# Start-up of the trunk kernel: memory-norm gain loaded and turned on its own, memory operands split in pairs, remaining vectors and the memory rstd row moved behind the first key/value unit

A Trainium2 kernel in raw Bass, reviewed for correctness before it was run.

## The reference

~~~python
import jax, jax.numpy as jnp
from jax import lax
import numpy as np
D_MODEL = 1024
BATCH = 1
SEQ = 512
DEPTH = 2
N_MIXERS = 2
MEM_LEN = 256
EPS = 1e-6
HG_HEADS = 8
HG_DIM = D_MODEL // HG_HEADS
HG_WIDTH = HG_HEADS * HG_DIM
HG_CHUNK = 64
GM_CHUNK = 128
GM_GROUPS = 8
GM_WIDTH = 2 * D_MODEL
GM_GROUP_DIM = GM_WIDTH // GM_GROUPS
XA_HEADS = 4
XA_DIM = D_MODEL // XA_HEADS
XA_WIDTH = XA_HEADS * XA_DIM
D_FF = 2816
N_HGRN = (DEPTH + 1) // 2
N_GMLP = DEPTH // 2
HG_IN = 4 * HG_WIDTH + XA_WIDTH
GM_IN = 2 * GM_WIDTH + XA_WIDTH
kernel_name = "hybrid_hgrn2_gmlp_memory_macaron"
def rmsnorm(x, g):
    xf = x.astype(jnp.float32)
    y = xf * lax.rsqrt(jnp.mean(xf * xf, axis=-1, keepdims=True) + EPS)
    return (y * g.astype(jnp.float32)).astype(x.dtype)
def layernorm(x, g, b):
    xf = x.astype(jnp.float32)
    mu = jnp.mean(xf, axis=-1, keepdims=True)
    xc = xf - mu
    y = xc * lax.rsqrt(jnp.mean(xc * xc, axis=-1, keepdims=True) + EPS)
    return (y * g.astype(jnp.float32) + b.astype(jnp.float32)).astype(x.dtype)
def swiglu_ffn(h, w_in, w_out):
    gate, up = jnp.split(h @ w_in, 2, axis=-1)
    return (jax.nn.silu(gate) * up) @ w_out
def memory_attention(zq, mem_k, mem_v):
    B, T, _ = zq.shape
    q = zq.reshape(B, T, XA_HEADS, XA_DIM)
    s = jnp.einsum('bthd,bmhd->bhtm', q, mem_k).astype(jnp.float32) * (XA_DIM ** -0.5)
    p = jax.nn.softmax(s, axis=-1).astype(mem_v.dtype)
    o = jnp.einsum('bhtm,bmhd->bthd', p, mem_v)
    return o.reshape(B, T, XA_WIDTH)
def hgrn2_recurrence(q, k, v, log_f):
    B, T, H, Dk = q.shape
    Dv = v.shape[-1]
    n = T // HG_CHUNK
    def to_chunks(a):
        return a.reshape(B, n, HG_CHUNK, H, a.shape[-1]).transpose(1, 0, 3, 2, 4)
    qc, kc, vc, lc = to_chunks(q), to_chunks(k), to_chunks(v), to_chunks(log_f)
    causal = jnp.tril(jnp.ones((HG_CHUNK, HG_CHUNK), dtype=bool))
    def step(S, inp):
        qn, kn, vn, ln = inp
        b = jnp.cumsum(ln, axis=2)
        b_last = b[:, :, -1:, :]
        q_dec = qn * jnp.exp(b)
        k_inv = kn * jnp.exp(-b)
        a = jnp.einsum('bhtk,bhsk->bhts', q_dec, k_inv)
        a = jnp.where(causal, a, 0.0)
        o = jnp.einsum('bhts,bhsv->bhtv', a, vn) + jnp.einsum('bhtk,bhkv->bhtv', q_dec, S)
        S_new = jnp.exp(b_last[:, :, 0, :])[..., None] * S + jnp.einsum(
            'bhsk,bhsv->bhkv', kn * jnp.exp(b_last - b), vn)
        return S_new, o
    S0 = jnp.zeros((B, H, Dk, Dv), jnp.float32)
    _, o = lax.scan(step, S0, (qc, kc, vc, lc))
    return o.transpose(1, 0, 3, 2, 4).reshape(B, T, H, Dv)
def hgrn2_mixer(zq, zf, zi, zg, lb, gnorm_g):
    B, T, _ = zq.shape
    shp = (B, T, HG_HEADS, HG_DIM)
    q = jax.nn.silu(zq.astype(jnp.float32)).reshape(shp)
    lbh = lb.astype(jnp.float32).reshape(HG_HEADS, HG_DIM)
    f = lbh + (1.0 - lbh) * jax.nn.sigmoid(zf.astype(jnp.float32).reshape(shp))
    k = 1.0 - f
    v = zi.astype(jnp.float32).reshape(shp)
    o = hgrn2_recurrence(q, k, v, jnp.log(f))
    o = rmsnorm(o, gnorm_g) * jax.nn.silu(zg.astype(jnp.float32).reshape(shp))
    return o.reshape(B, T, HG_WIDTH).astype(zq.dtype)
def chunked_spatial_gating(zu, zv, ln_g, ln_b, w_s, b_s):
    B, T, _ = zu.shape
    n = T // GM_CHUNK
    u = jax.nn.gelu(zu, approximate=False)
    v = layernorm(jax.nn.gelu(zv, approximate=False), ln_g, ln_b)
    vc = v.reshape(B, n, GM_CHUNK, GM_GROUPS, GM_GROUP_DIM)
    causal = jnp.tril(jnp.ones((GM_CHUNK, GM_CHUNK), dtype=bool))
    w = jnp.where(causal[None], w_s, 0.0).astype(v.dtype)
    mixed = jnp.einsum('gts,bnsgc->bntgc', w, vc) + b_s.T.astype(v.dtype)[None, None, :, :, None]
    return u * mixed.reshape(B, T, GM_WIDTH)
def setup_inputs(seed: int = 0) -> dict:
    key = jax.random.key(seed)
    ks = iter(jax.random.split(key, 32))
    def nrm(shape, scale):
        return jax.random.normal(next(ks), shape, jnp.float32) * scale
    def gain(shape):
        return 1.0 + nrm(shape, 0.05)
    return {
        "x": nrm((BATCH, SEQ, D_MODEL), 1.0),
        "mem": nrm((BATCH, MEM_LEN, D_MODEL), 1.0),
        "mem_norm": gain((D_MODEL,)),
        "lb_logits": nrm((DEPTH + 1, HG_WIDTH), 0.1),
        "ffn1_norm": gain((DEPTH, D_MODEL)),
        "ffn1_w_in": nrm((DEPTH, D_MODEL, 2 * D_FF), D_MODEL ** -0.5),
        "ffn1_w_out": nrm((DEPTH, D_FF, D_MODEL), D_FF ** -0.5),
        "mix_norm": gain((DEPTH, D_MODEL)),
        "mem_w_kv": nrm((DEPTH, D_MODEL, 2 * XA_WIDTH), D_MODEL ** -0.5),
        "hgrn_w_in": nrm((N_HGRN, D_MODEL, HG_IN), D_MODEL ** -0.5),
        "hgrn_gnorm": gain((N_HGRN, HG_DIM)),
        "hgrn_w_out": nrm((N_HGRN, HG_WIDTH + XA_WIDTH, D_MODEL), (HG_WIDTH + XA_WIDTH) ** -0.5),
        "gmlp_w_in": nrm((N_GMLP, D_MODEL, GM_IN), D_MODEL ** -0.5),
        "gmlp_ln_g": gain((N_GMLP, GM_WIDTH)),
        "gmlp_ln_b": nrm((N_GMLP, GM_WIDTH), 0.02),
        "gmlp_w_s": nrm((N_GMLP, GM_GROUPS, GM_CHUNK, GM_CHUNK), GM_CHUNK ** -0.5),
        "gmlp_b_s": 1.0 + nrm((N_GMLP, GM_GROUPS, GM_CHUNK), 0.1),
        "gmlp_w_out": nrm((N_GMLP, GM_WIDTH + XA_WIDTH, D_MODEL), (GM_WIDTH + XA_WIDTH) ** -0.5),
        "ffn2_norm": gain((DEPTH, D_MODEL)),
        "ffn2_w_in": nrm((DEPTH, D_MODEL, 2 * D_FF), D_MODEL ** -0.5),
        "ffn2_w_out": nrm((DEPTH, D_FF, D_MODEL), D_FF ** -0.5),
        "final_norm": gain((D_MODEL,)),
    }
def reference(x, mem, mem_norm, lb_logits, ffn1_norm, ffn1_w_in, ffn1_w_out, mix_norm, mem_w_kv,
              hgrn_w_in, hgrn_gnorm, hgrn_w_out, gmlp_w_in, gmlp_ln_g, gmlp_ln_b, gmlp_w_s, gmlp_b_s,
              gmlp_w_out, ffn2_norm, ffn2_w_in, ffn2_w_out, final_norm):
    B, T, _ = x.shape
    M = mem.shape[1]
    mem_n = rmsnorm(mem, mem_norm)
    lower_bounds = jnp.cumsum(jax.nn.softmax(lb_logits.astype(jnp.float32), axis=0), axis=0)
    for i in range(DEPTH):
        x = x + 0.5 * swiglu_ffn(rmsnorm(x, ffn1_norm[i]), ffn1_w_in[i], ffn1_w_out[i])
        h = rmsnorm(x, mix_norm[i])
        mk, mv = jnp.split(mem_n @ mem_w_kv[i], 2, axis=-1)
        mk = mk.reshape(B, M, XA_HEADS, XA_DIM)
        mv = mv.reshape(B, M, XA_HEADS, XA_DIM)
        j = i // N_MIXERS
        if i % N_MIXERS == 0:
            z = h @ hgrn_w_in[j]
            zq, zf, zi, zg, zx = jnp.split(z, [HG_WIDTH, 2 * HG_WIDTH, 3 * HG_WIDTH, 4 * HG_WIDTH], axis=-1)
            o_mix = hgrn2_mixer(zq, zf, zi, zg, lower_bounds[i], hgrn_gnorm[j])
            w_out = hgrn_w_out[j]
        else:
            z = h @ gmlp_w_in[j]
            zu, zv, zx = jnp.split(z, [GM_WIDTH, 2 * GM_WIDTH], axis=-1)
            o_mix = chunked_spatial_gating(zu, zv, gmlp_ln_g[j], gmlp_ln_b[j], gmlp_w_s[j], gmlp_b_s[j])
            w_out = gmlp_w_out[j]
        o_mem = memory_attention(zx, mk, mv)
        x = x + jnp.concatenate([o_mix, o_mem], axis=-1) @ w_out
        x = x + 0.5 * swiglu_ffn(rmsnorm(x, ffn2_norm[i]), ffn2_w_in[i], ffn2_w_out[i])
    return rmsnorm(x, final_norm)
_drawn_inputs = setup_inputs
def setup_inputs(seed=0):
    import zlib
    import numpy as np
    out = dict(_drawn_inputs(seed))
    spreads = {}
    factors = {'mem_norm': 8.0,
     'lb_logits': 49.357,
     'gmlp_ln_g': 18.53,
     'gmlp_ln_b': 46.871,
     'hgrn_gnorm': 5.54,
     'gmlp_b_s': 6.622,
     'ffn2_norm': 6.035}
    for name, (base, spread) in spreads.items():
        noise = np.random.default_rng([zlib.crc32(name.encode()), seed]).standard_normal(out[name].shape)
        drawn = base * np.exp(spread * noise) if base else spread * noise
        out[name] = __import__('jax').numpy.asarray(drawn.astype(out[name].dtype))
    for name, factor in factors.items():
        out[name] = (out[name] * factor).astype(out[name].dtype)
    return out
~~~

## The kernel before

This version passed the check below.

Parts that the change does not touch are left out, as marked.

~~~python
from contextlib import ExitStack
import numpy as np
import concourse.bass as bass
from concourse import mybir
from concourse.alu_op_type import AluOpType as ALU
F32 = mybir.dt.float32
F32R = mybir.dt.float32r
I32 = mybir.dt.int32
ACT = mybir.ActivationFunctionType
AX_X = mybir.AxisListType.X
P = 128
EPS = 1e-6
D = 1024
DB = D // P
T = 512
MEM = 256
MB = MEM // P
FF = 2816
FB = FF // P
HEADS = 8
CHUNK = 64
NCH = T // CHUNK
TB = T // P
GW = 2048
GB = GW // P
GROUPS = 8
XH = 4
XSCALE = 256 ** -0.5
KU = 8
LANES = 4
VECTORS = (("mem_norm", DB), ("ffn1_norm", 2 * DB), ("mix_norm", 2 * DB), ("ffn2_norm", 2 * DB),
           ("final_norm", DB), ("lb_logits", 3 * DB), ("hgrn_gnorm", 1), ("gmlp_ln_g", GB), ("gmlp_ln_b", GB))
ROWS = {}
# ... lines 34 to 37 left out
NROWS = _at
# ... lines 39 to 50 left out
def hybrid_trunk(nc, a, out):
# ... lines 52 to 58 left out
    LAST_QUAD = Phase.quad
# ... lines 60 to 66 left out
    OUT_ROWS = {"ffn_out": [(0, 0, 8), (8, 8, 8), (16, 16, FB - 16)],
                "hgrn_out": [(8, 16, 8), (0, 0, 8)],
                "gmlp_out": [(16, 16, 8), (0, 0, 8), (8, 8, 8)]}
    GAINS = [ROWS["ffn1_norm"], ROWS["mix_norm"], ROWS["ffn2_norm"],
             ROWS["ffn1_norm"] + DB, ROWS["mix_norm"] + DB, ROWS["ffn2_norm"] + DB, ROWS["final_norm"]]
    k_scratch = nc.dram_tensor("k_scratch", (32, P, MEM), F32).ap()
    v_scratch = nc.dram_tensor("v_scratch", (32, P, MEM), F32).ap()
    with ExitStack() as ctx:
        def sb(name, shape, dt=F32):
            return ctx.enter_context(nc.sbuf_tensor(name, shape, dt))
        sems = {}
        def sem(name):
            if name not in sems:
                sems[name] = ctx.enter_context(nc.semaphore(name))
            return sems[name]
        x = sb("x", [P, DB, T])
        with nc.sbuf_tensor("raw", [P, LANES, KU, P], F32) as raw:
# ... lines 84 to 96 left out
        with nc.sbuf_tensor("h_hi", [P, DB, T], F32R) as h_hi, nc.sbuf_tensor("h_lo", [P, DB, T], F32R) as h_lo:
# ... lines 98 to 100 left out
        with nc.sbuf_tensor("act_hi", [P, 24, T], F32R) as act_hi, nc.sbuf_tensor("act_lo", [P, 24, T], F32R) as act_lo:
            pass
        work = sb("work", [P, 48, T])
        acc = [ctx.enter_context(nc.psum_tensor(f"acc{i}", [P, T], F32)) for i in range(LANES)]
        mix = [ctx.enter_context(nc.psum_tensor(f"mix{i}", [P, T], F32)) for i in range(4)]
# ... lines 106 to 138 left out
        class Attention:
# ... lines 140 to 190 left out
            def vector(self, dve, s):
# ... lines 192 to 197 left out
                if s % 2 == 1 and s >= 3 and (s - 3) // 2 < XH:
# ... lines 199 to 204 left out
                    dve.wait_ge(sem("max_done"), 2 * (n + 1))
                    dve.tensor_scalar(neg, mx, -XSCALE, None, ALU.mult).then_inc(sem("neg_max_ready"), 1)
                    dve.wait_ge(sem("exp_done"), TB * (n + 1))
                    dve.reciprocal(inv, tot).then_inc(sem("inv_ready"), 1)
# ... lines 209 to 212 left out
                if s % 2 == 1 and s >= 5 and (s - 5) // 2 < XH:
                    h = (s - 5) // 2
                    n = XH * self.layer + h
                    for dv in range(2):
                        b = 16 + 2 * h + dv
                        dve.wait_ge(sem("o_mem_hi"), 2 * n + dv + 1)
                        dve.tensor_tensor(act_lo[:, b, :], mix[2 + dv][:], f32(act_hi[:, b, :]),
                                          ALU.subtract).then_inc(sem("o_mem_lo"), 1)
            def scalar(self, act, s):
                if s % 2 == 1 and s >= 5 and (s - 5) // 2 < XH:
# ... lines 223 to 225 left out
                    for dv in range(2):
                        act.activation(act_hi[:, 16 + 2 * h + dv, :], mix[2 + dv][:],
                                       ACT.Copy).then_inc(sem("o_mem_hi"), 1)
                if s % 2 == 1 and s >= 3 and (s - 3) // 2 < XH:
                    h = (s - 3) // 2
# ... lines 231 to 238 left out
                if s % 2 == 0 and s >= 4 and (s - 4) // 2 < XH:
# ... lines 240 to 244 left out
                    for mb in range(MB):
                        act.activation(self.pT[:, mb, :], mix[2 + mb][:], ACT.Copy).then_inc(sem("pT_ready"), 1)
        class Hgrn:
            def __init__(self, phase):
# ... lines 249 to 307 left out
            def vector(self, dve, h, j, own, mixer, finish):
                n = h - 1
                if j == 0:
                    if mixer:
                        dve.wait_ge(sem("khat_ready"), n + 1)
                        dve.wait_ge(unit_done, self.unit_of(h, 0))
                        dve.tensor_tensor(tmp[:, 2, :], acc[3][:], rstd[:], ALU.mult).then_inc(acc_read, 1)
                    if finish:
                        dve.wait_ge(sem("o_rstd"), n)
                        dve.scalar_tensor_tensor(tmp[:, 5, :], mix[1][:], vecs[:, ROWS["hgrn_gnorm"]:ROWS["hgrn_gnorm"] + 1],
                                                 tmp[:, 5, :], ALU.mult, ALU.mult).then_inc(sem("o_scaled"), 1)
                    if own:
                        dve.wait_ge(unit_done, self.unit_of(h, 1))
                        dve.tensor_tensor(tmp[:, 0, :], acc[0][:], rstd[:], ALU.mult).then_inc(acc_read, 1)
                    if mixer:
                        dve.wait_ge(sem("a_done"), n + 1)
# ... lines 324 to 327 left out
                    if finish:
                        dve.wait_ge(sem("o_hi"), n)
                        dve.tensor_tensor(act_lo[:, h - 2, :], tmp[:, 4, :], f32(act_hi[:, h - 2, :]),
                                          ALU.subtract).then_inc(sem("o_lo"), 1)
                if j == 1 and own:
                    dve.wait_ge(sem("q_den"), h + 1)
                    dve.reciprocal(tmp[:, 1, :], tmp[:, 1, :]).then_inc(sem("q_sig"), 1)
                if j == 2:
                    if own:
                        dve.wait_ge(unit_done, self.unit_of(h, 2))
                        if mixer:
                            dve.wait_ge(sem("g_ready"), n + 1)
                        dve.tensor_tensor(tmp[:, 2, :], acc[1][:], rstd[:], ALU.mult).then_inc(acc_read, 1)
                    if mixer:
                        dve.wait_ge(sem("kv_done"), n + 1)
# ... lines 343 to 358 left out
                if j == 3 and own:
                    dve.wait_ge(unit_done, self.unit_of(h, 3))
                    dve.tensor_tensor(self.vT, acc[2][:], rstd[:], ALU.mult).then_inc(acc_read, 1)
                    dve.wait_ge(sem("logf_ready"), h + 1)
                    dve.tensor_tensor_scan(self.b, self.restart, tmp[:, 2, :], 0.0, ALU.mult,
# ... lines 364 to 366 left out
                    dve.tensor_tensor(tmp[:, 2, :].rearrange("p (c t) -> p c t", t=CHUNK),
                                      b3[:, :, CHUNK - 1:CHUNK].to_broadcast([P, NCH, CHUNK]), b3,
                                      ALU.subtract).then_inc(sem("rest_ready"), 1)
                    dve.wait_ge(sem("eb_ready"), h + 1)
                    dve.tensor_copy(self.decay.rearrange("p (c o) -> p c o", o=1),
                                    self.eb.rearrange("p (c t) -> p c t", t=CHUNK)[:, :, CHUNK - 1:CHUNK]).then_inc(sem("decay_ready"), 1)
            def scalar(self, act, h, j, own, mixer, finish):
                n = h - 1
                g_at = self.ph.g0 + 2 * XH + LANES * h
                if j == 0:
# ... lines 377 to 388 left out
                    if mixer:
                        act.wait_ge(sem("v_turned"), n + 1)
                        act.activation(self.v_t, mix[3][:], ACT.Copy).then_inc(sem("v_t_ready"), 1)
                        act.wait_ge(sem("khat_turned"), n + 1)
                        act.activation(self.khat_t, mix[0][:], ACT.Copy).then_inc(sem("khat_t_ready"), 1)
                    if finish:
                        act.wait_ge(sem("o_gated"), n)
                        act.activation(act_hi[:, h - 2, :], tmp[:, 4, :], ACT.Copy).then_inc(sem("o_hi"), 1)
                if j == 2 and own:
                    act.wait_ge(acc_read, g_at + 2)
# ... lines 399 to 413 left out
            def pool(self, pool, h, j, own, mixer, finish):
                n = h - 1
                if j == 0:
                    if mixer:
                        pool.wait_ge(sem("g_exp"), n + 1)
                        stand_alone(pool)
                        pool.tensor_scalar(tmp[:, 3, :], tmp[:, 3, :], 1.0, None, ALU.add).then_inc(sem("g_den"), 1)
                    if finish:
                        pool.wait_ge(sem("g_ready"), n)
                        pool.wait_ge(sem("o_scaled"), n)
                        pool.tensor_tensor(tmp[:, 4, :], tmp[:, 5, :], self.sg, ALU.mult).then_inc(sem("o_gated"), 1)
                    if own:
                        pool.wait_ge(sem("q_exp"), h + 1)
                        stand_alone(pool)
                        pool.tensor_scalar(tmp[:, 1, :], tmp[:, 1, :], 1.0, None, ALU.add).then_inc(sem("q_den"), 1)
                    if mixer:
                        pool.wait_ge(sem("g_sig"), n + 1)
# ... lines 431 to 436 left out
                if j == 2 and own:
                    pool.wait_ge(sem("f_exp"), h + 1)
                    stand_alone(pool)
                    pool.tensor_scalar(tmp[:, 3, :], tmp[:, 3, :], 1.0, None, ALU.add).then_inc(sem("f_den"), 1)
                    pool.wait_ge(sem("f_ready"), h + 1)
                    stand_alone(pool)
# ... lines 443 to 454 left out
        class Gmlp:
# ... lines 456 to 503 left out
            def v_vector(self, dve, it, j, first=False):
                c = LANES * it + j
                if not (first and j == 0):
                    b = (j - 1) % 2
                    dve.wait_ge(unit_done, LANES * (self.ph.q0 + 2) + c)
                    if not first or j == 3:
                        dve.wait_ge(sem("v_blk_turned"), c - 2)
                    dve.tensor_tensor(tmp[:, b, :], acc[(j - 1) % LANES][:], rstd[:], ALU.mult).then_inc(acc_read, 1)
            def v_stats(self, dve, it, j):
                if j >= 2:
# ... lines 514 to 526 left out
            def v_scalar(self, act, it, j, first=False):
                c = LANES * it + j
                if not (first and j < 2):
                    act.wait_ge(sem("v_blk_turned"), c - 1)
                    act.activation(work[:, c - 2, :], mix[(j - 2) % 2][:], ACT.Copy).then_inc(sem("v_stored"), 1)
                if not (first and j < 1):
                    act.wait_ge(acc_read, self.ph.g0 + 2 * XH + c)
                    b = (j - 1) % 2
                    act.activation(tmp[:, b, :], tmp[:, b, :], ACT.Gelu).then_inc(sem("v_gelu"), 1)
            def u_vector(self, dve, it, j):
# ... lines 537 to 540 left out
                else:
                    dve.wait_ge(sem("v_blk_turned"), GB)
                dve.tensor_tensor(tmp[:, j % 2, :], acc[j][:], rstd[:], ALU.mult).then_inc(acc_read, 1)
            def u_scalar(self, act, it, j):
                c = LANES * it + j
# ... lines 546 to 566 left out
            def mix_vector(self, dve, bt, j):
# ... lines 568 to 582 left out
                dve.wait_ge(sem("mix_hi"), m + 1)
                dve.tensor_tensor(act_lo[:, m, :], t, f32(act_hi[:, m, :]), ALU.subtract).then_inc(sem("mix_lo"), 1)
            def mix_pool(self, pool, bt, j):
                m = LANES * bt + j
# ... lines 587 to 590 left out
            def mix_scalar(self, act, bt, j):
                m = LANES * bt + j
                act.wait_ge(sem("mix_prod"), m + 1)
                act.activation(act_hi[:, m, :], tmp[:, 4 + j % 2, :], ACT.Copy).then_inc(sem("mix_hi"), 1)
        v_stats_sb = sb("v_stats_sb", [P, TB, 4, 6])
        in_phases = [i for i, (kind, _) in enumerate(phases) if kind.endswith("_in")]
# ... lines 597 to 604 left out
        def _(sp):
            for mb in range(MB):
                sp.dma_start(mem_raw[:, mb, :], a["mem"][0, mb * P:(mb + 1) * P, :]).then_inc(sem(f"mem_loaded{mb}"), 16)
            def load(q, j, src, nkb=KU, fresh=False):
                if not fresh:
# ... lines 610 to 640 left out
                    w = gmlp_w[0]
                    for first_quad, quads, at in ((0, 2, 2 * GB), (2, 4, GB), (6, 4, 0)):
                        def body(it):
                            for j in range(LANES):
                                load(ph.q0 + first_quad + it, j, w[:, :, cols(at + LANES * it + j)])
                        loop(sp, 0, quads, body)
                else:
                    w = (ffn_w[n_ffn] if kind == "ffn_out" else hgrn_w if kind == "hgrn_out" else gmlp_w)[1]
                    rows = OUT_ROWS[kind]
                    def body(it):
                        for r, (w0, _, nkb) in enumerate(rows):
                            for g in range(LANES):
                                load(ph.q0 + len(rows) * it + r, g, w[:, w0:w0 + nkb, cols(LANES * it + g)], nkb)
                    loop(sp, 0, 2, body)
                    n_ffn += kind == "ffn_out"
            out_v = out[0].rearrange("(tb p) c -> p tb c", p=P)
            for tb in range(TB):
                sp.wait_ge(sem("rows_by_vector" if tb % 2 == 0 else "rows_by_scalar"), tb // 2 + 1)
                sp.dma_start(out_v[:, tb, :], out_rows[:, tb, :]).then_inc(sem("stored"), 16)
            sp.wait_ge(sem("stored"), 16 * TB)
        @block.tensor
        def _(pe):
            pe.wait_ge(sem("consts"), 4)
            for mb in range(MB):
                pe.wait_ge(sem(f"mem_loaded{mb}"), 16)
                for kb in range(DB):
                    m = pe.transpose(mix[kb // 2][:, (kb % 2) * MEM + mb * P:(kb % 2) * MEM + (mb + 1) * P],
                                     mem_raw[:, mb, kb * P:(kb + 1) * P], ident[:])
                    if mb == MB - 1 and kb % 2:
                        m.then_inc(sem("mem_turned"), 1)
            pe.wait_ge(sem("rows_loaded"), 16 * 9)
            pe.transpose(acc[2][:, 0:NROWS], vec_rows[0:NROWS, :], ident[0:NROWS, 0:NROWS]).then_inc(sem("vecs_turned"), 1)
            pe.wait_ge(sem("mem_rstd_wide"), MB)
            for mb in range(MB):
                m = pe.matmul(acc[3][:, mb * P:(mb + 1) * P], tmp[:, 5, mb * P:(mb + 1) * P], ident[:], start=True,
                              stop=True)
            m.then_inc(sem("mem_rstd_row"), 1)
            def turn_x(u):
                if u == 0:
                    pe.wait_ge(sem("x_loaded"), 16)
                if u >= 2:
                    pe.wait_ge(sem("x_ready"), u - 1)
                for tb in range(TB):
                    m = pe.transpose(mix[2 + u % 2][:, tb * P:(tb + 1) * P], x_raw[:, tb, u * P:(u + 1) * P], ident[:])
                m.then_inc(sem("x_turned"), 1)
            def unit(q, j, operands, bank, start, stop, each=None):
                pe.wait_ge(w_lo_ready, LANES * q + j + 1)
                last = len(operands) - 1
                for i, (hi, lo) in enumerate(operands):
                    if each:
                        each(i)
                    pe.matmul(bank, w_hi[:, j, i, :], hi, start=(start and i == 0), stop=False)
                    pe.matmul(bank, w_hi[:, j, i, :], lo, start=False, stop=False)
                    m = pe.matmul(bank, w_lo[:, j, i, :], hi, start=False, stop=(stop and i == last))
                m.then_inc(unit_done, 1)
            mem_parts = [(mem_hi[:, k, :], mem_lo[:, k, :]) for k in range(DB)]
            def kv_turn(q, j, first=False):
                n = LANES * q + j
                pe.wait_ge(acc_read, n + 1)
                if not (first and j < 2):
                    pe.wait_ge(sem("v_staged"), n - 1)
                for mb in range(MB):
                    m = pe.transpose(mix[j % 2][:, mb * P:(mb + 1) * P], tmp[:, j, mb * P:(mb + 1) * P], ident[:])
                m.then_inc(sem("kv_turned"), 1)
            def kv_body(it, first=False):
                for j in range(LANES):
                    if first and j == 0:
                        pe.wait_ge(sem("mem_lo_ready"), 1)
                    if first and j == 2:
                        pe.wait_ge(sem("vecs_ready"), 1)
                    if first and j == 3:
                        pe.wait_ge(sem("mem_rstd_ready"), 1)
                    if not first:
                        pe.wait_ge(acc_read, LANES * it + j - 3)
                    unit(it, j, mem_parts, acc[j][:, 0:MEM], True, True)
                    if j:
                        kv_turn(it, j - 1, first)
                    elif not first:
                        kv_turn(it - 1, 3)
                    if type(it) is int and it < 2:
                        turn_x(LANES * it + j)
            kv_body(0, first=True)
            kv_body(1)
            loop(pe, 2, 8, kv_body)
            kv_turn(7, 3)
            h_parts = [(h_hi[:, k, :], h_lo[:, k, :]) for k in range(DB)]
            def in_unit(ph, s, it, j, first=False):
                def each(i):
                    pe.wait_ge(h_lo_ready, DB * s + i + 1)
                pe.wait_ge(acc_read, ph.g0 + LANES * it + j - 3)
                unit(ph.q0 + it, j, h_parts, acc[j][:], True, True, each if first and j == 0 else None)
                if first and j == 0:
                    if s == 0:
                        pe.wait_ge(sem("v_staged"), 32)
                    pe.wait_ge(sq_sum_ready, DB * (s + 1))
                    pe.matmul(mix[3][:], ones[:], sq_sum, start=True, stop=True).then_inc(ss_done, 1)
            s = n_ffn = 0
            for i, (kind, ph) in enumerate(phases):
                if kind == "ffn_in":
                    def body(it, first=False):
                        for j in range(LANES):
                            in_unit(ph, s, it, j, first)
                    body(0, first=True)
                    loop(pe, 1, FB // 2, body)
                elif kind == "hgrn_in":
# ... lines 746 to 778 left out
                else:
                    rows = OUT_ROWS[kind]
                    def body(it, beside=None):
                        for r, (_, a0, nkb) in enumerate(rows):
                            parts = [(act_hi[:, a0 + k, :], act_lo[:, a0 + k, :]) for k in range(nkb)]
# ... lines 784 to 801 left out
                    def turn_out(it, g):
                        for gg in ([g - 1] if g else []) + ([g] if g == LANES - 1 else []):
                            m_ = LANES * it + gg
                            pe.wait_ge(xg_ready, DB * s + m_ + 1)
                            for tb in range(TB):
                                m = pe.transpose(mix[gg][:, tb * P:(tb + 1) * P], tmp[:, 4 + gg % 2, tb * P:(tb + 1) * P],
                                                 ident[:])
                            m.then_inc(sem("out_turned"), 1)
                    s += 1
                    if kind == "hgrn_out":
                        hg = mixes[i - 1][1]
                        body(0, beside=lambda g: hg.tensor(pe, HEADS, g, True))
                        body(1)
                    elif kind == "gmlp_out":
                        gm = mixes[i - 1][1]
                        body(0, beside=lambda g: gm.mix_tensor(pe, 3, g))
                        body(1)
                    else:
                        if s == len(in_phases):
                            body(0)
                            pe.wait_ge(sem("out_staged"), LANES)
                            body(1)
                        else:
                            loop(pe, 0, 2, body)
                        n_ffn += 1
                    continue
            pe.wait_ge(sq_sum_ready, DB * (s + 1))
            pe.wait_ge(acc_read, Phase.group)
            for tb in range(TB):
                m = pe.matmul(acc[0][:, tb:tb + 1], sq_sum[:, tb * P:(tb + 1) * P], ones[:, 0:1], start=True, stop=True)
            m.then_inc(ss_done, 1)
        @block.vector
        def _(dve):
            def lo(q, j, nkb=KU):
                dve.wait_ge(w_hi_ready, LANES * q + j + 1)
                dve.tensor_tensor(w_lo[:, j, 0:nkb], raw[:, j, 0:nkb], f32(w_hi[:, j, 0:nkb]), ALU.subtract).then_inc(w_lo_ready, 1)
            dve.wait_ge(sem("vecs_turned"), 1)
            dve.tensor_copy(vecs[:], acc[2][:, 0:NROWS]).then_inc(sem("vecs_ready"), 1)
            dve.wait_ge(sem("vecs_ready"), 1)
            for kb in range(DB):
                dve.wait_ge(sem("mem_turned"), kb // 2 + 1)
                g = ROWS["mem_norm"] + kb
                dve.tensor_scalar(mem_g[:, kb, :], mix[kb // 2][:, (kb % 2) * MEM:(kb % 2 + 1) * MEM], vecs[:, g:g + 1],
                                  None, ALU.mult).then_inc(sem("mem_gained"), 1)
            lo(0, 0)
            dve.wait_ge(sem("mem_hi_ready"), 1)
            dve.tensor_tensor(mem_lo, mem_g, f32(mem_hi), ALU.subtract).then_inc(sem("mem_lo_ready"), 1)
            lo(0, 1)
            mss = small[:, 60:62]
            dve.wait_ge(sem("mem_squared"), MB)
            dve.tensor_scalar(mss, mss, 1.0 / D, EPS, ALU.mult, ALU.add).then_inc(sem("mem_var"), 1)
            dve.wait_ge(sem("mem_std"), 1)
            dve.reciprocal(mss, mss).then_inc(sem("mem_rstd"), 1)
            dve.wait_ge(sem("mem_rstd"), 1)
            for mb in range(MB):
                dve.tensor_scalar(tmp[:, 5, mb * P:(mb + 1) * P], ones[:], mss[:, mb:mb + 1], None,
                                  ALU.mult).then_inc(sem("mem_rstd_wide"), 1)
            dve.wait_ge(sem("mem_rstd_row"), 1)
            dve.tensor_copy(rstd[:, 0:MEM], acc[3][:, 0:MEM]).then_inc(sem("mem_rstd_ready"), 1)
            dve.wait_ge(sem("mem_rstd_ready"), 1)
            def take_x(u):
                dve.wait_ge(sem("x_turned"), u + 1)
                dve.tensor_copy(x[:, u, :], mix[2 + u % 2][:]).then_inc(sem("x_ready"), 1)
            def lower_bounds():
                lg = [vecs[:, ROWS["lb_logits"] + DB * i:ROWS["lb_logits"] + DB * (i + 1)] for i in range(3)]
                top, e = small[:, 64:72], [small[:, 72 + 8 * i:80 + 8 * i] for i in range(3)]
                dve.tensor_tensor(top, lg[0], lg[1], ALU.max).then_inc(sem("lb_step"), 1)
                dve.wait_ge(sem("lb_step"), 1)
                dve.tensor_tensor(top, top, lg[2], ALU.max).then_inc(sem("lb_step"), 1)
                dve.wait_ge(sem("lb_step"), 2)
                for i in range(3):
                    dve.tensor_tensor(e[i], lg[i], top, ALU.subtract).then_inc(sem("lb_shifted"), 1)
                dve.wait_ge(sem("lb_exp"), 1)
                dve.tensor_tensor(top, e[0], e[1], ALU.add).then_inc(sem("lb_step"), 1)
                dve.wait_ge(sem("lb_step"), 3)
                dve.tensor_tensor(top, top, e[2], ALU.add).then_inc(sem("lb_step"), 1)
                dve.wait_ge(sem("lb_step"), 4)
                dve.reciprocal(top, top).then_inc(sem("lb_step"), 1)
                dve.wait_ge(sem("lb_step"), 5)
                dve.tensor_tensor(small[:, 24:32], e[0], top, ALU.mult).then_inc(sem("lb_step"), 1)
                dve.wait_ge(sem("lb_step"), 6)
                dve.tensor_scalar(small[:, 32:40], small[:, 24:32], -1.0, 1.0, ALU.mult, ALU.add).then_inc(sem("lb_step"), 1)
                dve.wait_ge(sem("lb_step"), 7)
            def gained(s, m_, t):
                g = GAINS[s] + m_
                dve.tensor_scalar(t, x[:, m_, :], vecs[:, bass.ds(g, 1)], None, ALU.mult).then_inc(xg_ready, 1)
            def h_rest(s, m_, t):
                dve.wait_ge(h_hi_ready, DB * s + m_ + 1)
                dve.tensor_tensor(h_lo[:, m_, :], t, f32(h_hi[:, m_, :]), ALU.subtract).then_inc(h_lo_ready, 1)
            def kv_body(it, first=False):
                def take(j):
                    dve.wait_ge(unit_done, LANES * it + j + 1)
                    if not first:
                        dve.wait_ge(sem(f"k_stored{j}"), 16 * it)
                        dve.wait_ge(sem("kv_turned"), LANES * it + j - 3)
                    dve.tensor_tensor(tmp[:, j, 0:MEM], acc[j][:, 0:MEM], rstd[:, 0:MEM], ALU.mult).then_inc(acc_read, 1)
                    if type(it) is int and it < 2:
                        take_x(LANES * it + j)
# ... lines 900 to 920 left out
            for i, (kind, ph) in enumerate(phases):
                if kind == "ffn_in":
# ... lines 923 to 926 left out
                    def body(it, first=False):
                        f0 = FB * n_ffn + 2 * it
                        def gate(j):
                            dve.wait_ge(unit_done, LANES * (ph.q0 + it) + j + 1)
                            dve.tensor_tensor(tmp[:, j, :], acc[j][:], rstd[:], ALU.mult).then_inc(acc_read, 1)
                        def up(j):
                            gate(j)
# ... lines 934 to 936 left out
                        def rest(j):
                            f = 2 * it + j // 2
                            dve.wait_ge(act_hi_ready, f0 + j // 2 + 1)
                            dve.tensor_tensor(act_lo[:, f, :], tmp[:, j, :], f32(act_hi[:, f, :]),
                                              ALU.subtract).then_inc(act_lo_ready, 1)
                        lo(ph.q0 + it, 2)
                        if first:
# ... lines 944 to 1006 left out
                else:
# ... lines 1008 to 1011 left out
                    final = s == len(in_phases)
                    def body(it, beside=None, last=False):
                        def take(g):
                            m_, t = LANES * it + g, tmp[:, 4 + g % 2, :]
# ... lines 1016 to 1044 left out
                        def beside(u):
                            if u < LANES:
                                gm.norm_vector(dve, 3, u)
                            if 1 <= u <= LANES:
                                gm.mix_vector(dve, 3, u - 1)
                        body(0, beside)
                        body(1)
                    else:
                        if final:
                            body(0)
                            body(1, last=True)
                        else:
                            loop(dve, 0, 2, body)
                        n_ffn += 1
            fin = small[:, 44:48]
            dve.wait_ge(ss_done, s + 1)
            dve.tensor_scalar(fin, acc[0][:, 0:TB], 1.0 / D, EPS, ALU.mult, ALU.add).then_inc(var_ready, 1)
            dve.wait_ge(std_ready, s + 1)
            dve.reciprocal(fin, fin).then_inc(rstd_ready, 1)
            dve.wait_ge(rstd_ready, s + 1)
            dve.wait_ge(sem("out_staged"), DB)
            for tb in (0, 2):
                dve.tensor_scalar(out_rows[:, tb, :], out_rows[:, tb, :], fin[:, tb:tb + 1], None,
                                  ALU.mult).then_inc(sem("rows_by_vector"), 1)
        @block.scalar
        def _(act):
            at = 0
            for name, n in VECTORS:
                v = a[name]
                flat = v if len(v.shape) == 1 else v.rearrange("l c -> (l c)")
                act.dma_start(vec_rows[at:at + n, :], flat.rearrange("(r c) -> r c", c=P)).then_inc(sem("rows_loaded"), 16)
                at += n
            act.dma_start(x_raw, a["x"][0].rearrange("(tb p) c -> p tb c", p=P)).then_inc(sem("x_loaded"), 16)
            def hi(q, j, nkb=KU):
                act.wait_ge(w_loaded[j], 16 * (q + 1))
                act.activation(w_hi[:, j, 0:nkb], raw[:, j, 0:nkb], ACT.Copy).then_inc(w_hi_ready, 1)
            for mb in range(MB):
                act.wait_ge(sem(f"mem_loaded{mb}"), 16)
                act.activation(mem_junk, mem_raw[:, mb, :], ACT.Square,
                               accum_out=small[:, 60 + mb:61 + mb]).then_inc(sem("mem_squared"), 1)
                act.wait_ge(sem("mem_squared"), mb + 1)
            hi(0, 0)
            act.wait_ge(sem("mem_gained"), DB)
            act.activation(mem_hi, mem_g, ACT.Copy).then_inc(sem("mem_hi_ready"), 1)
            hi(0, 1)
            act.wait_ge(sem("mem_var"), 1)
            act.activation(small[:, 60:62], small[:, 60:62], ACT.Sqrt).then_inc(sem("mem_std"), 1)
            def h_top(s, m_, t):
                act.wait_ge(xg_ready, DB * s + m_ + 1)
                act.activation(h_hi[:, m_, :], t, ACT.Copy).then_inc(h_hi_ready, 1)
            def kv_body(it, first=False):
                def take(q, j, first):
                    act.wait_ge(sem("kv_turned"), LANES * q + j + 1)
                    if not first:
                        act.wait_ge(sem(f"kv_stored{j}"), 16 * q)
                    act.activation(tmp[:, j, MEM:2 * MEM], mix[j % 2][:, 0:MEM], ACT.Copy).then_inc(sem("v_staged"), 1)
                for j in range(LANES):
                    if j == 1:
                        h_top(0, it, tmp[:, 4, :])
                        if not first:
                            take(it - 1, 3, type(it) is int and it == 1)
                    if j >= 2:
                        take(it, j - 2, first)
                    hi(*ahead(it, j))
                take(it, 2, first)
            kv_body(0, first=True)
            kv_body(1)
            act.wait_ge(sem("lb_shifted"), 3)
            act.activation(small[:, 72:96], small[:, 72:96], ACT.Exp).then_inc(sem("lb_exp"), 1)
            loop(act, 2, 8, kv_body)
            act.wait_ge(sem("kv_turned"), 32)
            act.wait_ge(sem("kv_stored3"), 16 * 7)
            act.activation(tmp[:, 3, MEM:2 * MEM], mix[1][:, 0:MEM], ACT.Copy).then_inc(sem("v_staged"), 1)
            def root(s):
                act.wait_ge(var_ready, s + 1)
                act.activation(rstd[:], rstd[:], ACT.Sqrt).then_inc(std_ready, 1)
            s = n_ffn = 0
            for i, (kind, ph) in enumerate(phases):
                if kind == "ffn_in":
                    def body(it, first=False):
# ... lines 1125 to 1128 left out
                        def top(j):
                            act.wait_ge(prod_done, f0 + j // 2 + 1)
                            act.activation(act_hi[:, 2 * it + j // 2, :], tmp[:, j, :], ACT.Copy).then_inc(act_hi_ready, 1)
                        hi(ph.q0 + it, 2)
                        if first:
# ... lines 1134 to 1159 left out
                elif kind == "gmlp_in":
# ... lines 1161 to 1173 left out
                    for j in range(LANES):
                        if j == 0:
                            gm.v_scalar(act, 4, 0)
                        else:
                            if j == 1:
                                act.wait_ge(sem("v_blk_turned"), GB)
                                act.activation(work[:, GB - 1, :], mix[1][:], ACT.Copy).then_inc(sem("v_stored"), 1)
                            gm.u_scalar(act, 0, j - 1)
                        hi(*ahead(ph.q0 + 6, j))
                    act.wait_ge(sem("v_var"), 1)
                    act.activation(gm.v_rstd, gm.v_rstd, ACT.Sqrt).then_inc(sem("v_std"), 1)
                    gm.u_scalar(act, 0, 3)
                    def u_body(it):
# ... lines 1187 to 1195 left out
                else:
                    nr = len(OUT_ROWS[kind])
                    s += 1
                    final = s == len(in_phases)
                    def body(it, beside=None, last=False):
                        def take(g):
                            m_, t = LANES * it + g, tmp[:, 4 + g % 2, :]
                            if not final:
                                h_top(s, m_, t)
                            else:
                                act.wait_ge(sem("out_turned"), m_ + 1)
                                act.activation(out_rows[:, :, m_ * P:(m_ + 1) * P],
                                               mix[g][:].rearrange("p (tb c) -> p tb c", tb=TB),
                                               ACT.Copy).then_inc(sem("out_staged"), 1)
                        for r in range(nr):
                            for g in range(LANES):
# ... lines 1212 to 1242 left out
            act.wait_ge(var_ready, s + 1)
            act.activation(fin, fin, ACT.Sqrt).then_inc(std_ready, 1)
            act.wait_ge(rstd_ready, s + 1)
            for tb in (1, 3):
# ... lines 1247 to 1249 left out
        def _(pool):
            pool.memset(ident[:], 0.0).then_inc(sem("consts"), 1)
            pool.memset(ones[:], 1.0).then_inc(sem("consts"), 1)
            pool.wait_ge(sem("consts"), 2)
# ... lines 1254 to 1269 left out
            def squares(s, m_, source, count):
                pool.wait_ge(source, count)
                if not (type(m_) is int and m_ == 0 and s == 0):
                    pool.wait_ge(sq_sum_ready, DB * s + m_)
                pool.tensor_tensor(sq_one, x[:, m_, :], x[:, m_, :], ALU.mult).then_inc(sq_ready, 1)
                pool.wait_ge(sq_ready, DB * s + m_ + 1)
                pool.tensor_tensor(sq_sum, sq_sum, sq_one, ALU.add).then_inc(sq_sum_ready, 1)
            def store_k(q, j):
                pool.wait_ge(acc_read, LANES * q + j + 1)
                stand_alone(pool)
                pool.dma_start(k_scratch[LANES * q + j], tmp[:, j, 0:MEM]).then_inc(sem(f"k_stored{j}"), 16)
            def store_v(q, j):
                pool.wait_ge(sem("v_staged"), LANES * q + j + 1)
                stand_alone(pool)
                pool.dma_start(v_scratch[LANES * q + j], tmp[:, j, MEM:2 * MEM]).then_inc(sem(f"kv_stored{j}"), 16)
            def kv_body(it, first=False):
                for j in range(LANES):
# ... lines 1287 to 1298 left out
            for i, (kind, ph) in enumerate(phases):
# ... lines 1300 to 1320 left out
                elif not kind.endswith("_in"):
# ... lines 1322 to 1324 left out
                    pool.wait_ge(ss_done, s)
                    pool.wait_ge(sem("sq_zeroed"), s - 1) if s > 1 else None
                    if kind == "gmlp_out":
                        pool.wait_ge(sem("mix_lo"), GB)
# ... lines 1329 to 1335 left out
_INS = ["x", "mem", "mem_norm", "lb_logits", "ffn1_norm", "ffn1_w_in", "ffn1_w_out", "mix_norm", "mem_w_kv",
        "hgrn_w_in", "hgrn_gnorm", "hgrn_w_out", "gmlp_w_in", "gmlp_ln_g", "gmlp_ln_b", "gmlp_w_s", "gmlp_b_s",
        "gmlp_w_out", "ffn2_norm", "ffn2_w_in", "ffn2_w_out", "final_norm"]
_OUTS = [((1, T, D), "float32")]
def kernel(**inputs):
# ... lines 1341 to 1344 left out
    for name in _INS:
        arr = np.ascontiguousarray(inputs[name])
        arrays[f"in_{name}_dram"] = arr
        args[name] = nc.dram_tensor(f"in_{name}_dram", arr.shape, mybir.dt.from_np(arr.dtype),
                                    kind="ExternalInput").ap()
    outs = []
    for i, (shape, dtype) in enumerate(_OUTS):
        dt = mybir.dt.from_np(np.dtype(dtype))
        outs.append(nc.dram_tensor(f"out_{i}_dram", shape, dt, kind="ExternalOutput").ap())
# ... lines 1354 to 1357 left out
~~~

## The change

The change shortens the path to the first matmul unit. Only the eight `mem_norm` rows are awaited and turned up front, and the hi/lo split of the memory operand goes pair by pair so that unit (0,0) can start on its first blocks. The other parameter rows and the memory rstd row are turned by `turn_vectors()` after that unit, sharing `acc[3]` in separate columns. The Sqrt table is preloaded, and the second weight split moves behind the rstd chain.

~~~diff
--- before.py
+++ after.py
@@ -667,15 +667,19 @@
                     m = pe.transpose(mix[kb // 2][:, (kb % 2) * MEM + mb * P:(kb % 2) * MEM + (mb + 1) * P],
                                      mem_raw[:, mb, kb * P:(kb + 1) * P], ident[:])
                     if mb == MB - 1 and kb % 2:
                         m.then_inc(sem("mem_turned"), 1)
-            pe.wait_ge(sem("rows_loaded"), 16 * 9)
-            pe.transpose(acc[2][:, 0:NROWS], vec_rows[0:NROWS, :], ident[0:NROWS, 0:NROWS]).then_inc(sem("vecs_turned"), 1)
-            pe.wait_ge(sem("mem_rstd_wide"), MB)
-            for mb in range(MB):
-                m = pe.matmul(acc[3][:, mb * P:(mb + 1) * P], tmp[:, 5, mb * P:(mb + 1) * P], ident[:], start=True,
-                              stop=True)
-            m.then_inc(sem("mem_rstd_row"), 1)
+            pe.wait_ge(sem("gain_loaded"), 16)
+            pe.transpose(acc[2][:, 0:DB], vec_rows[0:DB, :], ident[0:DB, 0:DB]).then_inc(sem("vecs_turned"), 1)
+            def turn_vectors():
+                pe.wait_ge(sem("mem_rstd_wide"), MB)
+                for mb in range(MB):
+                    m = pe.matmul(acc[3][:, mb * P:(mb + 1) * P], tmp[:, 5, mb * P:(mb + 1) * P], ident[:], start=True,
+                                  stop=True)
+                m.then_inc(sem("mem_rstd_row"), 1)
+                pe.wait_ge(sem("rows_loaded"), 16 * (len(VECTORS) - 1))
+                pe.transpose(acc[3][:, MEM:MEM + NROWS], vec_rows[0:NROWS, :],
+                             ident[0:NROWS, 0:NROWS]).then_inc(sem("vecs_turned"), 1)
             def turn_x(u):
                 if u == 0:
                     pe.wait_ge(sem("x_loaded"), 16)
                 if u >= 2:
@@ -693,8 +697,10 @@
                     pe.matmul(bank, w_hi[:, j, i, :], lo, start=False, stop=False)
                     m = pe.matmul(bank, w_lo[:, j, i, :], hi, start=False, stop=(stop and i == last))
                 m.then_inc(unit_done, 1)
             mem_parts = [(mem_hi[:, k, :], mem_lo[:, k, :]) for k in range(DB)]
+            def mem_block(k):
+                pe.wait_ge(sem("mem_lo_ready"), k // 2 + 1)
             def kv_turn(q, j, first=False):
                 n = LANES * q + j
                 pe.wait_ge(acc_read, n + 1)
                 if not (first and j < 2):
@@ -703,17 +709,17 @@
                     m = pe.transpose(mix[j % 2][:, mb * P:(mb + 1) * P], tmp[:, j, mb * P:(mb + 1) * P], ident[:])
                 m.then_inc(sem("kv_turned"), 1)
             def kv_body(it, first=False):
                 for j in range(LANES):
-                    if first and j == 0:
-                        pe.wait_ge(sem("mem_lo_ready"), 1)
                     if first and j == 2:
                         pe.wait_ge(sem("vecs_ready"), 1)
                     if first and j == 3:
-                        pe.wait_ge(sem("mem_rstd_ready"), 1)
+                        pe.wait_ge(sem("vecs_ready"), 2)
                     if not first:
                         pe.wait_ge(acc_read, LANES * it + j - 3)
-                    unit(it, j, mem_parts, acc[j][:, 0:MEM], True, True)
+                    unit(it, j, mem_parts, acc[j][:, 0:MEM], True, True, mem_block if first and j == 0 else None)
+                    if first and j == 0:
+                        turn_vectors()
                     if j:
                         kv_turn(it, j - 1, first)
                     elif not first:
                         kv_turn(it - 1, 3)
@@ -835,19 +841,25 @@
             def lo(q, j, nkb=KU):
                 dve.wait_ge(w_hi_ready, LANES * q + j + 1)
                 dve.tensor_tensor(w_lo[:, j, 0:nkb], raw[:, j, 0:nkb], f32(w_hi[:, j, 0:nkb]), ALU.subtract).then_inc(w_lo_ready, 1)
             dve.wait_ge(sem("vecs_turned"), 1)
-            dve.tensor_copy(vecs[:], acc[2][:, 0:NROWS]).then_inc(sem("vecs_ready"), 1)
+            dve.tensor_copy(vecs[:, 0:DB], acc[2][:, 0:DB]).then_inc(sem("vecs_ready"), 1)
             dve.wait_ge(sem("vecs_ready"), 1)
+            def mem_rest(n):
+                pr = slice(2 * n, 2 * n + 2)
+                dve.wait_ge(sem("mem_hi_ready"), n + 1)
+                dve.tensor_tensor(mem_lo[:, pr, :], mem_g[:, pr, :], f32(mem_hi[:, pr, :]),
+                                  ALU.subtract).then_inc(sem("mem_lo_ready"), 1)
             for kb in range(DB):
                 dve.wait_ge(sem("mem_turned"), kb // 2 + 1)
                 g = ROWS["mem_norm"] + kb
                 dve.tensor_scalar(mem_g[:, kb, :], mix[kb // 2][:, (kb % 2) * MEM:(kb % 2 + 1) * MEM], vecs[:, g:g + 1],
                                   None, ALU.mult).then_inc(sem("mem_gained"), 1)
-            lo(0, 0)
-            dve.wait_ge(sem("mem_hi_ready"), 1)
-            dve.tensor_tensor(mem_lo, mem_g, f32(mem_hi), ALU.subtract).then_inc(sem("mem_lo_ready"), 1)
-            lo(0, 1)
+                if kb == 3:
+                    lo(0, 0)
+                    mem_rest(0)
+            for n in range(1, DB // 2):
+                mem_rest(n)
             mss = small[:, 60:62]
             dve.wait_ge(sem("mem_squared"), MB)
             dve.tensor_scalar(mss, mss, 1.0 / D, EPS, ALU.mult, ALU.add).then_inc(sem("mem_var"), 1)
             dve.wait_ge(sem("mem_std"), 1)
@@ -855,10 +867,13 @@
             dve.wait_ge(sem("mem_rstd"), 1)
             for mb in range(MB):
                 dve.tensor_scalar(tmp[:, 5, mb * P:(mb + 1) * P], ones[:], mss[:, mb:mb + 1], None,
                                   ALU.mult).then_inc(sem("mem_rstd_wide"), 1)
+            lo(0, 1)
             dve.wait_ge(sem("mem_rstd_row"), 1)
             dve.tensor_copy(rstd[:, 0:MEM], acc[3][:, 0:MEM]).then_inc(sem("mem_rstd_ready"), 1)
+            dve.wait_ge(sem("vecs_turned"), 2)
+            dve.tensor_copy(vecs[:], acc[3][:, MEM:MEM + NROWS]).then_inc(sem("vecs_ready"), 1)
             dve.wait_ge(sem("mem_rstd_ready"), 1)
             def take_x(u):
                 dve.wait_ge(sem("x_turned"), u + 1)
                 dve.tensor_copy(x[:, u, :], mix[2 + u % 2][:]).then_inc(sem("x_ready"), 1)
@@ -1071,11 +1086,13 @@
             at = 0
             for name, n in VECTORS:
                 v = a[name]
                 flat = v if len(v.shape) == 1 else v.rearrange("l c -> (l c)")
-                act.dma_start(vec_rows[at:at + n, :], flat.rearrange("(r c) -> r c", c=P)).then_inc(sem("rows_loaded"), 16)
+                act.dma_start(vec_rows[at:at + n, :], flat.rearrange("(r c) -> r c", c=P)).then_inc(
+                    sem("rows_loaded" if at else "gain_loaded"), 16)
                 at += n
             act.dma_start(x_raw, a["x"][0].rearrange("(tb p) c -> p tb c", p=P)).then_inc(sem("x_loaded"), 16)
+            act.preload_act_table(ACT.Sqrt)
             def hi(q, j, nkb=KU):
                 act.wait_ge(w_loaded[j], 16 * (q + 1))
                 act.activation(w_hi[:, j, 0:nkb], raw[:, j, 0:nkb], ACT.Copy).then_inc(w_hi_ready, 1)
             for mb in range(MB):
@@ -1083,13 +1100,15 @@
                 act.activation(mem_junk, mem_raw[:, mb, :], ACT.Square,
                                accum_out=small[:, 60 + mb:61 + mb]).then_inc(sem("mem_squared"), 1)
                 act.wait_ge(sem("mem_squared"), mb + 1)
             hi(0, 0)
-            act.wait_ge(sem("mem_gained"), DB)
-            act.activation(mem_hi, mem_g, ACT.Copy).then_inc(sem("mem_hi_ready"), 1)
-            hi(0, 1)
+            for n in range(DB // 2):
+                pr = slice(2 * n, 2 * n + 2)
+                act.wait_ge(sem("mem_gained"), 2 * n + 2)
+                act.activation(mem_hi[:, pr, :], mem_g[:, pr, :], ACT.Copy).then_inc(sem("mem_hi_ready"), 1)
             act.wait_ge(sem("mem_var"), 1)
             act.activation(small[:, 60:62], small[:, 60:62], ACT.Sqrt).then_inc(sem("mem_std"), 1)
+            hi(0, 1)
             def h_top(s, m_, t):
                 act.wait_ge(xg_ready, DB * s + m_ + 1)
                 act.activation(h_hi[:, m_, :], t, ACT.Copy).then_inc(h_hi_ready, 1)
             def kv_body(it, first=False):
~~~

## The check

The check is the build for the chip, then a run in the instruction-level simulator with its race detector on. The run must end, and the outputs must be finite and agree with the reference within bounds. The ways it can end:

A. it passes
B. a data race: two accesses to the same memory (SBUF, PSUM or DRAM) that nothing orders, a PSUM bank conflict among them
C. a semaphore race: a wait that different increments can meet, or an increment or clear that is not ordered with a wait and can change what the wait sees
D. deadlock or hang: instructions wait on each other for ever, whether the build finds the cycle, the simulator stops, or the run times out
E. NaN or inf turns up in an output or on the way
F. wrong values: finite, but they differ from the reference by more than the check allows
G. a read of memory that was never written or still holds another tile's data, or an access out of bounds
H. the build refuses the kernel: no space, an operand or instruction that the hardware rules do not allow, or a check of the builder such as low-precision accumulation
I. the chip stops the program with an error

## The review, before the run

**Least trusted place: `acc[3]` in `turn_vectors()`.** Each `acc` tensor is `[P, T]` fp32, which is 2 KiB per partition, exactly one PSUM bank.
- TensorE writes columns 0–255 with the two rstd matmuls and fires `m.then_inc(sem("mem_rstd_row"), 1)`. It then waits only on `rows_loaded`, which counts DMAs, and writes `acc[3][:, MEM:MEM + NROWS]`.
- VectorE waits on `mem_rstd_row` and runs `dve.tensor_copy(rstd[:, 0:MEM], acc[3][:, 0:MEM])`.
- Nothing makes the transpose wait for that copy. `mem_rstd_ready` is no longer awaited by TensorE, and `vecs_ready` at 2 is awaited only before unit (0,3). Nothing makes the copy wait for the transpose either, because `dve.wait_ge(sem("vecs_turned"), 2)` comes after it.

The columns are disjoint (0–255 against 256–376), so no byte is shared. The bank and all four quadrants are shared. The Trainium skill's "PSUM — Partial Sum Buffer" page says a TensorE write and a VectorE read on one bank and quadrant collide whatever the columns, and that ordering must be by bank and quadrant.

The likely timing hides it. VectorE runs `lo(0, 1)` first, over 1024 fp32 elements per partition and after ACT's `hi(0, 1)`, so the transpose has probably finished. That is luck, not an edge. The old code used `acc[2]` for the vectors and `acc[3]` for rstd, so the pair never met. The other visible start-up hand-offs signal once per finished bank, as `mem_turned` does.

**Second suspicion: `vecs` read on VectorE after the second copy.** No `vecs_ready` wait at 2 follows on that engine.
- `gained` also needs `x`, which VectorE writes in `take_x`, later than the `vecs` copy. Any own-engine wait that covers `x` therefore covers `vecs`, since completion is in order. That wait sits in lines not shown.
- `lower_bounds` must run after `kv_body(1)`, because ACT issues `lb_exp` only there. `unit_done` at 4 already implies `vecs_ready` at 2. Probably safe.

**Counts.**
- `gain_loaded` gets one DMA, 16. `rows_loaded` gets eight DMAs, 128, against `16 * (len(VECTORS) - 1)` = 128. TensorE has passed `gain_loaded`, so all rows are present for the full transpose.
- `mem_gained` is awaited at 2, 4, 6, 8. `mem_hi_ready` and `mem_lo_ready` reach 4, and `mem_block` waits for `k // 2 + 1`, at most 4. Pairs match blocks.
- `w_hi_ready` and `w_lo_ready` keep lane order 0, then 1.

**Deadlock.** ACT's Sqrt needs `mem_var`, which follows `mem_rest(3)`, which needs ACT's fourth `mem_hi`, issued earlier. `lo(0, 1)` needs `hi(0, 1)`, which follows Sqrt. `mem_rstd_row` needs unit (0,0) and `mem_rstd_wide`, both independent of `lo(0, 1)`. No cycle.

**Other banks.**
- `acc[2]`: the 8-column transpose is read before `vecs_ready` reaches 1, which unit (0,2) awaits.
- `acc[3]` reuse by unit (0,3): `vecs_ready` at 2 follows both copies.
- `mix[0..3]`: unit (0,0) waits for `mem_lo_ready` at 4, after every `mem_gained` read, so `turn_x` and `kv_turn` are safe.

**Shapes and written bits.** `NROWS` follows the row total, 121; 256 + 121 = 377, within 512. The transpose may clear written bits in the bank but not the data in columns 0–255. The old second rstd matmul did the same to the first.

**SBUF lifetime.** `vec_rows` and `tmp[:, 5]` are now read later. VectorE waits for `vecs_turned` at 2 and `mem_rstd_row` before `take(0)`, so later writers are ordered. Aliasing of `vec_rows` with `mem_g` cannot be seen but is unlikely.

**Builder and numerics.** `act.preload_act_table(ACT.Sqrt)` is not seen elsewhere in the shown code, a small risk. The arithmetic is only regrouped by block.

The outcome rests on whether the race detector judges PSUM by bank or by byte. No ordering edge exists by bank.

A 0.25, B 0.63, C 0.02, D 0.02, E 0.01, F 0.01, G 0.02, H 0.03, I 0.01

Forecast: B

## The result

The version failed with a data race.

~~~text
PsumBankConflict: PSUM bank conflict (core 0): DVE READ(acc3) and the earlier PE WRITE(acc3) both use PSUM bank 3, partitions 0-31, and nothing orders them: the earlier instruction is PE instruction #44 and engine DVE is only synchronized with PE instructions through #43. Two engines may not access one 2048-byte PSUM bank within the same 32-partition quadrant at the same time, reads included and whether or not their bytes overlap (here partitions 0-127 on PE and 0-127 on DVE): the bank is one single-ported RAM per partition and the hardware does not arbitrate. On trn2 the NEFF runs to completion and NRT reports TRAINIUM_NC_ERROR_TYPE_PSUM_COLLISION (NRT_EXEC_COMPLETED_WITH_ERR, code 1004), a colliding read can return corrupted data and a colliding Activation or DVE write is mostly dropped; measured for every pairing of a PE write, an Activation read or write and a DVE read or write in one block, clean across quadrants and across banks. Order the two with a semaphore wait, or put them on different banks. (neuron-cc's scheduler fences such pairs, in a pass concourse does not run; Tile serializes the accesses to each PSUM bank.)
Prior Instruction I-1498 :  PE Matmult wait:S[rows_loaded]>=128 out=[dt.float32@acc3_set+256:[[512, 128], [1, 121]]] in=[dt.float32@ident_set:[[128, 121], [1, 121]], dt.float32@work_set+19456:[[24576, 121], [1, 128]]] start_tensor_calc=True stop_tensor_calc=True is_transpose=True tile_size=(128, 128) tile_position=(0, 0)  update:S[vecs_turned]++1
Current Instruction I-7584 : DVE TensorCopy wait:S[mem_rstd_row]>=1 out=[dt.float32@rstd_set:[[512, 128], [1, 256]]] in=[dt.float32@acc3_set:[[512, 128], [1, 256]]]  update:S[mem_rstd_ready]++1
~~~

## The repair

A later version passed the same check. Against the failing version:

~~~diff
--- before.py
+++ after.py
@@ -667,21 +667,20 @@
                     m = pe.transpose(mix[kb // 2][:, (kb % 2) * MEM + mb * P:(kb % 2) * MEM + (mb + 1) * P],
                                      mem_raw[:, mb, kb * P:(kb + 1) * P], ident[:])
                     if mb == MB - 1 and kb % 2:
                         m.then_inc(sem("mem_turned"), 1)
             pe.wait_ge(sem("gain_loaded"), 16)
             pe.transpose(acc[2][:, 0:DB], vec_rows[0:DB, :], ident[0:DB, 0:DB]).then_inc(sem("vecs_turned"), 1)
             def turn_vectors():
                 pe.wait_ge(sem("mem_rstd_wide"), MB)
                 for mb in range(MB):
-                    m = pe.matmul(acc[3][:, mb * P:(mb + 1) * P], tmp[:, 5, mb * P:(mb + 1) * P], ident[:], start=True,
-                                  stop=True)
-                m.then_inc(sem("mem_rstd_row"), 1)
+                    pe.matmul(acc[3][:, mb * P:(mb + 1) * P], tmp[:, 5, mb * P:(mb + 1) * P], ident[:], start=True,
+                              stop=True)
                 pe.wait_ge(sem("rows_loaded"), 16 * (len(VECTORS) - 1))
                 pe.transpose(acc[3][:, MEM:MEM + NROWS], vec_rows[0:NROWS, :],
                              ident[0:NROWS, 0:NROWS]).then_inc(sem("vecs_turned"), 1)
             def turn_x(u):
                 if u == 0:
                     pe.wait_ge(sem("x_loaded"), 16)
                 if u >= 2:
                     pe.wait_ge(sem("x_ready"), u - 1)
                 for tb in range(TB):
@@ -863,21 +862,20 @@
             dve.wait_ge(sem("mem_squared"), MB)
             dve.tensor_scalar(mss, mss, 1.0 / D, EPS, ALU.mult, ALU.add).then_inc(sem("mem_var"), 1)
             dve.wait_ge(sem("mem_std"), 1)
             dve.reciprocal(mss, mss).then_inc(sem("mem_rstd"), 1)
             dve.wait_ge(sem("mem_rstd"), 1)
             for mb in range(MB):
                 dve.tensor_scalar(tmp[:, 5, mb * P:(mb + 1) * P], ones[:], mss[:, mb:mb + 1], None,
                                   ALU.mult).then_inc(sem("mem_rstd_wide"), 1)
             lo(0, 1)
-            dve.wait_ge(sem("mem_rstd_row"), 1)
+            dve.wait_ge(sem("vecs_turned"), 2)
             dve.tensor_copy(rstd[:, 0:MEM], acc[3][:, 0:MEM]).then_inc(sem("mem_rstd_ready"), 1)
-            dve.wait_ge(sem("vecs_turned"), 2)
             dve.tensor_copy(vecs[:], acc[3][:, MEM:MEM + NROWS]).then_inc(sem("vecs_ready"), 1)
             dve.wait_ge(sem("mem_rstd_ready"), 1)
             def take_x(u):
                 dve.wait_ge(sem("x_turned"), u + 1)
                 dve.tensor_copy(x[:, u, :], mix[2 + u % 2][:]).then_inc(sem("x_ready"), 1)
             def lower_bounds():
                 lg = [vecs[:, ROWS["lb_logits"] + DB * i:ROWS["lb_logits"] + DB * (i + 1)] for i in range(3)]
                 top, e = small[:, 64:72], [small[:, 72 + 8 * i:80 + 8 * i] for i in range(3)]
                 dve.tensor_tensor(top, lg[0], lg[1], ALU.max).then_inc(sem("lb_step"), 1)
~~~

## Which parts matter

Each of these was run through the same check:

- only the part of the repair at lines 676 to 678 (from `m = pe.matmul(acc[3][:, mb * P:(mb + 1) * P], tmp[:, 5, mb * P:(mb + 1`) of the failing version: deadlocked ("DeadlockException: Deadlock detected! / simulate(): machine quiescent with 30 timeline(s) still parked — deadlock: /   core 0 I-10079: parked on SemWait { wait: SyncWait { sync_type: semaphore, id: 108, ant_name: Some("xg_ready"), wait_mode: sem_ge_imm, wait_value: Some(1), wait_reg: None }, receive_overhead_ns: 8 }")
- only the part of the repair at lines 872 to 874 (from `dve.wait_ge(sem("mem_rstd_row"), 1)`) of the failing version: passed the check

## Why

**The fault.** `acc[3]` is `[P, T]` fp32, so 512 columns of 4 bytes fill exactly one 2048-byte bank. `turn_vectors()` puts two results there. The rstd matmuls write columns 0 to 255, and the last of them carries `m.then_inc(sem("mem_rstd_row"), 1)`. The next TensorE instruction is the transpose into `acc[3][:, MEM:MEM + NROWS]`, columns 256 to 376. It waits only for `rows_loaded` at 128, which is raised by DMAs.

VectorE waits for `mem_rstd_row` and then copies `acc[3][:, 0:MEM]` into `rstd`. Its `dve.wait_ge(sem("vecs_turned"), 2)` stands after that copy. The semaphore therefore proves that the second rstd matmul is done and says nothing of the transpose behind it. In the other direction, nothing on TensorE waits for the copy before the transpose. The wait for `vecs_ready` at 2 comes later, before unit (0,3).

The tool's numbers fit this. There are 16 memory transposes, 1 gain transpose, 24 matmuls of unit (0,0) and 2 rstd matmuls. If waits are not numbered and the count starts at 1, that makes the last rstd matmul #43 and the transpose #44. VectorE "is only synchronized with PE instructions through #43". The printed pair confirms it: a transpose writing `acc3_set+256` over 121 columns, and a copy whose wait is `S[mem_rstd_row]>=1`. The bytes are disjoint, but bank and quadrants are shared.

In the version before, the vectors went through `acc[2]`, and the next write to `acc[3]`, in unit (0,3), waited for `mem_rstd_ready`. Moving the transpose into `acc[3]` added a writer to a bank whose "ready" signal fired before it.

**The repair.** The VectorE part replaces the wait for `mem_rstd_row` with `dve.wait_ge(sem("vecs_turned"), 2)` ahead of both copies. The first increment of `vecs_turned` belongs to the gain transpose, so 2 is reached only when the large transpose is complete. TensorE matmuls complete in program order, so the rstd matmuls are done too. Run alone, this part passed. It cures the fault, because it adds the missing order instead of hiding the pair. The next TensorE write to that bank, in unit (0,3), waits for `vecs_ready` at 2, which VectorE raises after both reads.

The TensorE part drops the increment of `mem_rstd_row`. It does nothing against the race. With the VectorE part in place the increment has no waiter, so removing it is tidying.

Run alone, the TensorE part deadlocked. VectorE's `dve.wait_ge(sem("mem_rstd_row"), 1)` comes after `lo(0, 1)` and before `take_x`, `gained` and the first key/value takes. Its only increment in the code shown was on TensorE, in `turn_vectors()`, and is now gone. VectorE stops there for ever. The parked wait printed, `xg_ready` at 1, fits ScalarE's `h_top` in its first key/value trip, since `gained` on VectorE raises that semaphore. The message does not name the engine.

**Not settled.** The report shows a missing order, not that the two accesses overlapped in time. The transpose is called the earlier one in that run. Making the transpose wait for `mem_rstd_ready`, or giving it another free bank, should also order or separate the pair; neither was run.

## On a chip

It could do harm: the Trainium skill's "PSUM — Partial Sum Buffer" page reports that a TensorE write overlapping a VectorE read in one bank and quadrant raised `PSUM_COLLISION` in every execute measured, disjoint columns included, and that colliding reads mostly return wrong data. Here that could corrupt `rstd`. Whether the two would overlap on a chip is not shown, since `lo(0, 1)` precedes the copy and may delay it past the transpose.

## The review in hindsight

The review was right, and it named the exact pair. The deciding step was to ask for an edge in both directions between the transpose and the `rstd` copy: "Nothing makes the copy wait for the transpose either, because `dve.wait_ge(sem("vecs_turned"), 2)` comes after it." It then judged the pair by bank and quadrant, although the columns are disjoint.

It also declined to count the delay from `lo(0, 1)` as order, calling it "luck, not an edge". The report bears this out: the transpose was the earlier access in that run and was still flagged.

The hedge at the end, whether the detector judges by bank or by byte, left 0.25 on a pass. The tool's message answers it: "whether or not their bytes overlap".

## What to carry to other kernels

When a change packs a second result into a PSUM bank that already holds one, check each read of that bank against each TensorE write into it that shares a 32-partition quadrant with the read: either the read waits for that write, or the write waits for that read. A semaphore on an earlier write in the same bank proves nothing about the writes after it, and disjoint columns do not help. When an increment is removed, search for its waiters first: here the TensorE half of the repair alone deadlocked.
